# A change to a kernel

A Trainium2 kernel in raw Bass. Each change is traced through the code before it is run; then its result is given, and at the end why.

## The inputs

From the reference program:

~~~python
D_MODEL = 1024
BATCH = 1
SEQ = 512
DEPTH = 1
CHUNK = 64
POOL_WIDTH = D_MODEL // 2
POOL_GROUPS = 4
POOL_GROUP_DIM = POOL_WIDTH // POOL_GROUPS
POOL_WINDOWS = (2, 4, 8, 16)
CONV_WIDTH = D_MODEL // 2
CONV_K = 31
D_FF = 4 * D_MODEL
IN_COLS = POOL_WIDTH + 2 * CONV_WIDTH + 2 * D_MODEL
EPS = 1e-6
NSA_HEADS = 8
NSA_KV_GROUPS = 2
NSA_HPG = NSA_HEADS // NSA_KV_GROUPS
NSA_HEAD_DIM = 64
N_NSA_BRANCH = 3
CMP_LEN = 32
CMP_STRIDE = 16
CMP_HIDDEN = 128
SLC_LEN = 64
SLC_TOPK = 16
WINDOW = 512
Q_BLOCK = 128
FORCE_SCORE = 1.0e4
GLA_HEADS = 4
GLA_DK = 64
GLA_DV = 128
GLA_GATE_RANK = 16
GLA_GATE_TAU = 16.0
GLA_CHUNK = 64
ROPE_THETA = 500000.0
ROPE_DIM = NSA_HEAD_DIM // 4
D_FF_2 = (8 * D_MODEL + 3 * 256 - 1) // (3 * 256) * 256
NEG_INF = -1e30
NSA_Q_COLS = NSA_HEADS * NSA_HEAD_DIM
NSA_KV_COLS = N_NSA_BRANCH * 2 * NSA_KV_GROUPS * NSA_HEAD_DIM
NSA_GATE_COLS = NSA_HEADS * N_NSA_BRANCH
GLA_QK_COLS = GLA_HEADS * GLA_DK
GLA_V_COLS = GLA_HEADS * GLA_DV
def setup_inputs(seed=0):
    out = dict(first_inputs(seed))
    for name, value in second_inputs(seed + 1).items():
        if name != "x":
            out[name + "_2"] = value
    return out
def setup_inputs(seed=0):
    import zlib
    import numpy as np
    out = dict(_drawn_inputs(seed))
    spreads = {}
    factors = {'conv_b': 2.851,
     'conv_ln_b': 5.95,
     'norm_mix_2': 6.48,
     'cmp_pe_k_2': 8.0,
     'cmp_pe_v_2': 38.038,
     'cmp_k_w1_2': 3.97,
     'cmp_k_w2_2': 4.038,
     'gla_gate_b_2': 5.708,
     'gla_norm_2': 8.0,
     'norm_ffn_2': 17.057}
    for name, (base, spread) in spreads.items():
        noise = np.random.default_rng([zlib.crc32(name.encode()), seed]).standard_normal(out[name].shape)
        drawn = base * np.exp(spread * noise) if base else spread * noise
        out[name] = jnp.asarray(drawn.astype(out[name].dtype))
    for name, factor in factors.items():
        out[name] = (out[name] * factor).astype(out[name].dtype)
    return out
~~~

## The kernel

This version passes the check below. Parts that the changes do not touch are left out, as marked.

~~~python
import itertools
import numpy as np
import concourse.bass as bass
from concourse import mybir
from contextlib import ExitStack
P = 128
T = 512
D = 1024
KT = D // P
TT = T // P
POOL_G = 4
CONV_K = 31
# ... lines 13 to 75 left out
def build(nc, a, out):
# ... lines 77 to 79 left out
    def at(name, shape, dt, kb):
        return nc.alloc_sbuf_tensor_at(name, [P] + shape, dt, offset=16512 + int(kb * KB))
# ... lines 82 to 89 left out
    CB = 96
    IDENT = at("ident", [P], f32, CB)
# ... lines 92 to 101 left out
    SB = 105
    SQ = [at(f"sq{i}", [T], f32, SB + 2 * i) for i in range(2)]
    HS = [at(f"h_now{i}", [T], f32, SB + 4 + 2 * i) for i in range(2)]
    SQA, RS, RSTD = (at(n, [T], f32, SB + 8 + 2 * j) for j, n in enumerate(("sq_sum", "root", "rstd")))
    ROOTR, RSTDR = at("root_rows", [P], f32, SB + 10), at("rstd_rows", [P], f32, SB + 10.5)
# ... lines 107 to 124 left out
    SG = [at(f"glu_tanh{i}", [T], f32, SB + 4 + 2 * i) for i in range(2)]
# ... lines 126 to 131 left out
    RL = [at(f"relu{i}", [T], f32, SB + 4 + 2 * i) for i in range(2)]
    SMRAW, SMLO = at("small_raw", [KT, P], f32, SB + 4), at("small_lo", [KT, P], f32r, SB + 4)
    SMHI = at("small_hi", [KT, P], f32r, R1 + 82)
    UHI, ULO = at("u_hi", [KT, T], f32r, R1), at("u_lo", [KT, T], f32r, R1 + 16)
    FF = [at(f"f_now{i}", [T], f32, SB + 2 * i) for i in range(2)]
    G = [nc.alloc_psum_tensor(f"gemm{i}", [P, T], f32) for i in range(4)]
    M = [nc.alloc_psum_tensor(f"misc{i}", [P, T], f32) for i in range(4)]
    ctx = ExitStack()
    sems = {}
    def S(name):
        if name not in sems:
            sems[name] = ctx.enter_context(nc.semaphore(name))
        return sems[name]
# ... lines 145 to 150 left out
            [("small", 1, 1), ("gla", 6, 2), ("nsa", 5, 2), ("merge_b", 4, 2), ("merge_a", 4, 2), ("branch2", 4, 4), ("wout", 4, 2),
             ("fup0", 8, 2), ("fup1", 8, 2), ("fdown0", 4, 2), ("fup2", 6, 2), ("fdown1", 4, 2), ("fdown2", 3, 2), ("fdown_end", 1, 4)]:
        PH[name] = (s_at, n, b_at, bps)
        s_at, b_at = s_at + n, b_at + n * bps
    N_SLABS = s_at
    BLOCKS_BEFORE = []
    for s0, n, b0, bps in PH.values():
        BLOCKS_BEFORE += [b0 + j * bps for j in range(n)]
    BLOCKS_BEFORE.append(b_at)
    PIECES = [4 if PH["nsa"][0] + 3 <= s < PH["nsa"][0] + 5 else 3 if PH["branch2"][0] <= s < PH["branch2"][0] + 4 else 2
              for s in range(N_SLABS)]
    def raw_full(s):
        if s in EARLY:
            return S(f"up_raw_ready{EARLY[s]}"), 32
        return raw_ready[SLOT[s]], 16 * sum(PIECES[x] for x in range(s + 1) if x not in EARLY and SLOT[x] == SLOT[s])
    def wide(t):
        return t[:].rearrange("p k c -> p (k c)").rearrange("p (k c) -> p k c", c=2 * SLAB)
    def evac_at(m, i=0, per=0):
        return evac[m % 4], m // 4 + 2 + i * (per // 4)
    EARLY = {PH["up0"][0] + 1: 0, PH["up0"][0] + 2: 1, PH["small"][0]: 2}
    SLABS_AT = [3 if s == PH["up0"][0] else 2 if s == PH["small"][0] + 1 else 1 for s in range(N_SLABS)]
    EARLY_RAW, EARLY_HI, EARLY_LO = UPRAW + [SMRAW], UPHI + [SMHI], UPLO + [SMLO]
    RING_SLABS = [s for s in range(N_SLABS) if s not in EARLY]
    SLOT = {s: r % RING for r, s in enumerate(RING_SLABS)}
    PREV = {s: RING_SLABS[r - RING] for r, s in enumerate(RING_SLABS) if r >= RING}
    def raw_of(s):
        return EARLY_RAW[EARLY[s]] if s in EARLY else RAW[SLOT[s]]
    def hi_of(s):
        return EARLY_HI[EARLY[s]] if s in EARLY else WHI[SLOT[s]]
    def lo_of(s):
        return EARLY_LO[EARLY[s]] if s in EARLY else WLO[SLOT[s]]
    def part(t, s):
        if s == PH["small"][0]:
            return t[:, :, 0:P]
        return t[:, 0:6, :] if s >= PH["fdown2"][0] else t[:]
    def col(name, j=0, h=False):
        return PV[:, ROW0[name] + j:ROW0[name] + j + 1]
    def tiles(ap):
        return ap.rearrange("(k p) c -> p k c", p=P)
    w_in, w_po, w_co, w_o = (tiles(a[n][0]) for n in ("w_in", "w_pool_out", "w_conv_out", "w_o"))
    w_up, w_down = tiles(a["w_up"][0]), tiles(a["w_down"][0])
    ds = bass.ds
    block = ctx.enter_context(nc.Block())
    CONST_DMAS = 4
    ONEB, GTH, GATES = at("one", [1], f32, CB + 8), at("gate_tanh_small", [TT, 24], f32, CB + 8.125), at("gates", [TT, 24], f32, CB + 8.5)
    EL = at("gla_chunk_decay", [2, TT], f32, CB + 8.875)
    W1 = [at(f"cmp_w1_{i}", [16, P], f32, R1 + 8 * i) for i in range(2)]
    A = at("gla_attn", [GLA_H, T], f32, R1 + 16)
    OSB = at("gla_out", [GLA_H, T], f32, R1 + 16)
    RG = at("gla_gate", [GLA_H, T], f32, R1 + 24)
    QG, KG = at("q_gla", [2, T], f32, R1 + 32), at("k_gla", [2, T], f32, R1 + 36)
    VG = at("v_gla", [TT, GLA_H, GLA_DV], f32, R1 + 40)
    CUM, SMALL = at("log_decay", [2, T], f32, R1 + 48), at("lr_and_gates", [T], f32, R1 + 52)
    LEVM = at("level_masks", [LEVELS + 1, P], mybir.dt.uint8, R1 + 54)
    LEV32 = at("level_masks32", [LEVELS + 1, P], f32, R1 + 55)
    QL, KL = at("q_level", [2, T], f32, R1 + 55), at("k_level", [2, T], f32, R1 + 59)
    QLS, KLS = [at("q_level_even", [2, T], f32, R1), QL], [at("k_level_even", [2, T], f32, R1 + 4), KL]
    RESET = at("chunk_start", [T], f32, R1 + 59)
    RS4 = at("gla_roots", [T], f32, R1 + 56)
    SQH = [SQ[0][:], SQ[1][:], KL[:, 0, :], KL[:, 1, :]]
    ONE32 = at("one_32nd", [P], f32, CB + 6.5)
    ST = at("gla_state", [2, 3, GLA_DV], f32, R1 + 63)
    KTOK = at("k_tokens", [TT, GLA_H * GLA_DK], f32, SB + 4)
    VS = [at(f"v_stage{i}", [T], f32, SB + 10 + 2 * i) for i in range(2)]
    QR, QT = at("q_raw", [4, T], f32, R1 + 66), at("q_rope", [4, T], f32, R1 + 32)
    KR, VT = at("k_rope", [2, T], f32, R1 + 74), at("v_tokens", [2, TT, P], f32, R1 + 78)
    RAWC = at("kv_cmp_raw", [2, T], f32, R1 + 82)
    RK = at("k_swapped", [2, T], f32, SB + 10)
    COS, SIN = at("cos", [T], f32, SB + 8), at("sin", [T], f32, R1 + 86)
    OBHI, OBLO = at("ob_hi", [4, T], f32r, R1 + 40), at("ob_lo", [4, T], f32r, R1 + 48)
    WINDOWS_DONE = (0 + 1 + 2 + 3) + 3 + 16
    ZP = at("cmp_windows", [2, 16, 2 * 32], f32, R1 + 48)
    PES = at("cmp_positions_swapped", [2, 16], f32, R1 + 58)
    VBD = at("v_cmp_blocks", [2, 4 * HD], f32, R1 + 82)
    W2 = [at(f"cmp_w2_{i}", [HD], f32, CB + 6 + 0.25 * i) for i in range(2)]
    HT, HX = at("cmp_tanh", [P], f32, R1 + 64.5), at("cmp_hidden", [P], f32, R1 + 65)
    HXT, KC = at("cmp_hidden_T", [4, 32], f32, R1 + 65.5), at("k_cmp", [32], f32, R1 + 60)
# ... lines 228 to 233 stand in the diff
    FS = [at(f"o_factor{i}", [2], f32, R1 + 86.5 + 0.0625 * i) for i in range(2)]
    OAHI, OALO = at("oa_hi", [4, T], f32r, R1 + 66), at("oa_lo", [4, T], f32r, R1 + 56)
    FG = [at(f"ffn_now{i}", [T], f32, R1 + 82 + 2 * i) for i in range(2)]
    OTK = at("out_tokens", [TT, D], f32, R1)
    XG = at("x_gained", [KT, T], f32, R1 + 16)
    ROOT_TOK, RSTD_TOK = at("out_root", [TT], f32, SB + 12), at("out_rstd", [TT], f32, SB + 12.5)
    SQE = at("end_squares", [2, T], f32, R1 + 82)
    END, HALF = PH["fdown_end"][2], T // 2
    GE = [G[(END + q) % 4] for q in range(4)]
    OUT_BANKS = [M[0], M[1], M[2], GE[0], GE[1], M[0], M[1], M[2]]
    OUT_AT = [1, 2, 3, 4, 5, 7, 6, 8]
    MEAN_BANKS = [M[3], GE[2]]
    X_BANKS = G + M[1:4] + [G[2]]
    X_ORDER = (2, 0, 1, 3, 4, 5, 6, 7)
    read = [S(f"misc_read{i}") for i in range(4)]
    STEPS = 8 * TT
# ... lines 250 to 256 stand in the diff
    SIDE = [slice(0, HALF), slice(HALF, T)]
    FFN_ROOT, FFN_RSTD = 5, 3
    @block.sync
    def _(sp):
        for t in range(TT):
            sp.dma_start(XTOK[:, t, :], a["x"][0, t * P:(t + 1) * P, :]).then_inc(S(f"x_loaded{t}"), 16)
        def load(s, pieces):
            assert len(pieces) == PIECES[s]
            if s in EARLY:
                if s == PH["small"][0]:
                    sp.wait_ge(S("fhi_ready"), 4 * KT)
                else:
                    sp.wait_ge(S("block_full"), PH["wo"][2])
                for dst, src in pieces:
                    sp.dma_start(dst, src).then_inc(S(f"up_raw_ready{EARLY[s]}"), 16)
                return
            if s in PREV:
                sp.wait_ge(S("lo_done"), PREV[s] + 1)
            for dst, src in pieces:
                sp.dma_start(dst, src).then_inc(raw_ready[SLOT[s]], 16)
        def halves(s, w, k0, c0, kts=KT):
            h, raw = kts // 2, raw_of(s)
            return [(raw[:, 0:h, :], w[:, k0:k0 + h, c0:c0 + SLAB]),
                    (raw[:, h:kts, :], w[:, k0 + h:k0 + kts, c0:c0 + SLAB])]
        def run(name, w, k0=0, c0=0, kts=KT):
            s0, n = PH[name][0:2]
            for j in range(n):
                load(s0 + j, halves(s0 + j, w, k0, c0 + SLAB * j, kts))
        for c in range(CC):
            raw = raw_of(c)
            load(c, [(raw[:, :, 0:P], w_in[:, :, 512 + c * P:512 + (c + 1) * P]),
                     (raw[:, :, P:SLAB], w_in[:, :, 1024 + c * P:1024 + (c + 1) * P])])
            if c == 1:
                for dst, src in [(RECIP[:], a["c_recip"].rearrange("p (g n) -> p g n", n=16)),
                                 (CAUS32[:], a["c_causal"]),
                                 (CMPM32[:], a["c_cmp_mask"].rearrange("p (t n) -> p t n", n=32)),
                                 (W2G[0:16, :], a["gla_gate_w2_2"][0])]:
                    sp.dma_start(dst, src).then_inc(S("consts_loaded"), 16)
                sp.dma_start(POOLW[:], a["pool_w"][0].rearrange("g c d -> c g d")).then_inc(S("pool_w_loaded"), 16)
        for j in range(2):
            load(4 + j, halves(4 + j, w_in, 0, SLAB * j))
        for j in range(8):
            load(6 + j, halves(6 + j, w_in, 0, 1536 + SLAB * j))
        for name, w in (("pool_out", w_po), ("conv_out", w_co)):
            for j in range(2):
                s = PH[name][0] + j
                load(s, [(wide(raw_of(s))[:, k:k + 2, :], w[:, k:k + 2, 2 * SLAB * j:2 * SLAB * (j + 1)]) for k in (0, 2)])
        run("wo", w_o)
        for ch in range(4):
            run(f"up{ch}", w_up, c0=1024 * ch)
            if ch:
                run(f"down{ch - 1}", w_down, k0=KT * (ch - 1))
        run("down3", w_down, k0=KT * 3)
        w_2 = tiles(a["w_in_2"][0])
        s0 = PH["small"][0]
        raw = raw_of(s0)
        load(s0, [(raw[:, :, 0:32], w_2[:, :, C2_LR:C2_LR + 32]),
                  (raw[:, :, 32:P], w_2[:, :, C2_GATE:C2_GATE + 96])])
        for j, c0 in enumerate((C2_QG, C2_KG, C2_VG, C2_VG + SLAB, C2_RG, C2_RG + SLAB,
                                C2_KV, C2_KV + SLAB, C2_KV + 2 * SLAB)):
            load(s0 + 1 + j, halves(s0 + 1 + j, w_2, 0, c0))
        for j in range(2):
            raw = raw_of(s0 + 10 + j)
            load(s0 + 10 + j, [(raw[:, :, :].rearrange("p k (b g d) -> p k b g d", b=2, g=2)[:, :, b, g, :],
                                w_2[:, :, g * 4 * HD + (2 * j + b) * HD:g * 4 * HD + (2 * j + b + 1) * HD])
                               for b in range(2) for g in range(2)])
        s0 = PH["merge_b"][0]
        for j, q in enumerate((2, 3, 0, 1)):
            if j == 3:
                mk = BLOCKS_BEFORE[PH["nsa"][0]]
                sp.wait_ge(S("swap_zeroed"), 2)
                for k in (2, 4, 6, 7, 8, 9):
                    sp.wait_ge(*evac_at(mk + k))
                for swapped, x in ((RK, KR), (QT, QR)):
                    for base in (0, HD):
                        for half in (0, 8):
# ... lines 333 to 363 left out
    def _(pe):
        def gemm(s, m, kts, col0, hi, lo, ready=None):
            pe.wait_ge(evac[m % 4], m // 4 + 1)
            bank, first = G[m % 4], True
            for n, kt in enumerate(kts):
                if ready:
                    ready(n)
                for w, x in ((hi_of, hi), (hi_of, lo), (lo_of, hi)):
                    last = n == len(kts) - 1 and w is lo_of
                    mm = nc.tensor.matmul(bank[:], w(s)[:, kt, col0:col0 + P], x(n), start=first, stop=last)
# ... lines 374 to 414 left out
        def spread_rstd(bank, n):
            pe.wait_ge(S("rows_inverted"), n)
            for j in range(TT):
                mm = nc.tensor.matmul(bank[:, j * P:(j + 1) * P], SEL[:, j:j + 1].broadcast_to([P, P]), RSTDR[:], start=True, stop=True)
# ... lines 419 to 484 left out
        def end_by_halves(name, hi, lo, q, first, last):
            s, m = PH[name][0] + 3, PH[name][2] + 6 + q % 2
            bank = G[m % 4] if q < 2 else M[q]
            if first == 0 and q < 2:
                pe.wait_ge(evac[m % 4], m // 4 + 1)
            for n in range(first, last):
                w, x = ((hi_of, hi), (hi_of, lo), (lo_of, hi))[n % 3]
                mm = nc.tensor.matmul(bank[:, 0:HALF], w(s)[:, n // 3, P * (q % 2):P * (q % 2) + P], x[:, n // 3, SIDE[q // 2]],
# ... lines 493 to 503 left out
        def half_spread(half, bank):
            rows = slice(64 * half, 64 * half + 64)
            for j in range(2):
                mm = nc.tensor.matmul(bank[:, j * P:(j + 1) * P], SEL[rows, 2 * half + j:2 * half + j + 1].broadcast_to([64, P]),
# ... lines 508 to 580 left out
        misc = [Count(x) for x in read]
        def take(b):
            if misc[b].n or misc[b].extra:
                misc[b].wait(pe)
            misc[b].n += 1
            return M[b]
# ... lines 587 to 629 left out
        b1 = take(1)
        for t in range(TT):
            mm = nc.tensor.transpose(b1[:, t * 64:t * 64 + 64], SMALL[0:64, t * P:(t + 1) * P], IDENT[0:64, 0:64])
        mm.then_inc(S("gates_T"), 1)
        for j in range(2):
            nc.tensor.matmul(take(2 + j)[:], W2G[0:16, j * P:(j + 1) * P], SMALL[0:16, :], start=True, stop=True).then_inc(S("decay_in"), 1)
        slab(s0 + 2, h(UHI), h(ULO))
        slab(s0 + 3, h(HHI), h(HLO), ready=h_ready(hlo))
        def to_tokens(src, bank, sem):
            for t in range(TT):
                mm = nc.tensor.transpose(bank[:, t * P:(t + 1) * P], src[:, t * P:(t + 1) * P], IDENT[:])
            mm.then_inc(S(sem), 1)
        def v_head(hd):
            pe.wait_ge(*evac_at(BLOCKS_BEFORE[s0 + 3] + hd))
            to_tokens(VS[hd % 2], take(hd), "v_T")
# ... lines 645 to 651 left out
        def level(l):
# ... lines 653 to 656 left out
            for j in range(2):
                banks = take(2 * j), take(2 * j + 1)
# ... lines 659 to 671 left out
        def v_branch(i):
            pe.wait_ge(*evac_at(BLOCKS_BEFORE[s0 + 7] + 3 + 2 * i))
            to_tokens(VS[i], take(0), "vb_T")
# ... lines 675 to 685 left out
        for j in range(2):
            to_tokens(KL[:, j, :], take(j), "k_T")
# ... lines 688 to 690 left out
        for j in range(2):
            bank = take(2 + j)
            for c in range(3):
                for q in range(2):
                    hd = 2 * j + q
                    mm = nc.tensor.matmul(bank[q * 64:q * 64 + 64, c * P:(c + 1) * P], KTOK[:, c, hd * 64:hd * 64 + 64],
# ... lines 697 to 702 left out
        for j in range(2):
            banks = take(2 * j), take(2 * j + 1)
# ... lines 705 to 716 left out
        for hd in range(GLA_H):
            pe.wait_ge(S("gla_sq_ready"), hd + 1)
            bank = take(0) if hd == 0 else bank
            nc.tensor.matmul(bank[32 * hd:32 * hd + 32, :], INV[128][:, 0:32], SQH[hd], start=True, stop=True).then_inc(S("gla_mean"), 1)
        gate_block(2)
        pe.wait_ge(S("gla_rstd"), 1)
        for hd in range(GLA_H):
            nc.tensor.matmul(take((hd + 1) % 4)[:], ONE32[32 * hd:32 * hd + 32, :], RS4[32 * hd:32 * hd + 32, :],
# ... lines 725 to 730 left out
        bank = take(2)
        for j in range(16):
            for kv in range(2):
                mm = nc.tensor.matmul(bank[64 * kv:64 * kv + 64, 0:P], ZP[:, kv, j, :], W1[kv][:, j, :], start=j == 0, stop=j == 15)
# ... lines 735 to 744 left out
                mm = nc.tensor.matmul(G[m % 4][:], w(s)[:, n // 3, P * b:P * b + P], y[:, n // 3, :], start=n == 0, stop=n == 23)
            if last == 24:
                mm.then_inc(S("block_full"), 1)
        misc[2].wait(pe)
        nc.tensor.transpose(take(3)[:, 0:P], HX[:], IDENT[:]).then_inc(S("hidden_T"), 1)
        gate_part(6, 0, 8)
        misc[3].wait(pe)
        bank = take(0)
        for g in range(2):
            mm = nc.tensor.matmul(bank[64 * g:64 * g + 64, 0:N_CMP], W2[0][:], HXT[:, g, 0:N_CMP], start=True, stop=True)
        mm.then_inc(S("kc_full"), 1)
        bank = take(1)
        for g in range(2):
            mm = nc.tensor.matmul(bank[0:32, 64 * g:64 * g + 64], HXT[:, 2 + g, :], W2[1][:], start=True, stop=True)
        mm.then_inc(S("vc_full"), 1)
        gate_part(6, 8, 12)
        misc[0].wait(pe)
        pe.wait_ge(S("masks_ready"), 1)
        banks = take(2), take(3)
        for g in range(2):
            nc.tensor.matmul(banks[g][:].rearrange("p (t h n) -> p t h n", h=4, n=32), IDENTB[:],
                             CMPMB[:].unsqueeze(2).broadcast_to([P, TT, 4, 32]), start=True, stop=False)
        for t in range(TT):
            for q in range(4):
                o = P * t + 32 * q
                for g in range(2):
                    mm = nc.tensor.matmul(banks[g][:, o:o + N_CMP], QR[64 * g:64 * g + 64, q, t * P:(t + 1) * P],
                                          KC[64 * g:64 * g + 64, 0:N_CMP], start=False, stop=t == TT - 1 and q == 3)
                    if t == TT - 1 and q == 3:
                        mm.then_inc(S("cmp_scores"), 1)
        gate_part(6, 12, 24)
        gate_block(7)
        pe.wait_ge(S("cmp_scaled"), 2)
        for t in range(TT):
            bank = take(t // 2) if t % 2 == 0 else bank
            for g in range(2):
                mm = nc.tensor.transpose(bank[:, (2 * (t % 2) + g) * P:(2 * (t % 2) + g + 1) * P],
                                         PC[:].rearrange("p t h n -> p t (h n)")[:, t, P * g:P * (g + 1)], IDENT[:])
            mm.then_inc(S("probs_T_full"), 1)
        sM, _, mM, _ = PH["merge_a"]
        def gate_matmuls(first, last):
            for x in range(first, last):
                bl, kt, n = x // 24, x % 24 // 3, x % 3
                m, s = mM + bl, sM + bl // 2
                if x % 48 == 0:
                    pe.wait_ge(S("lo_done"), s + 1)
                if x % 24 == 0:
                    if bl < 2:
                        for b in range(mM - 4, mM):
                            if b % 4 == bl:
                                pe.wait_ge(*evac_at(b))
                    else:
                        pe.wait_ge(*evac_at(m - 2))
                w, y = ((hi_of, HHI), (hi_of, HLO), (lo_of, HHI))[n]
                mm = nc.tensor.matmul(G[bl % 2][:], w(s)[:, kt, P * (bl % 2):P * (bl % 2) + P], y[:, kt, :],
                                      start=x % 24 == 0, stop=x % 24 == 23)
                if x % 24 == 23:
                    mm.then_inc(S("block_full"), 1)
        def scores(step):
            t, i, q = step // 8, step % 8 // 4, step % 4
            banks, w = SCORE[step % 2], t * P
            if step >= 2:
                pe.wait_ge(S("exp_done"), 2 * step - 2)
            for g in range(2):
                nc.tensor.matmul(banks[g][:, w:w + P], IDENTB[:], CAUSB[:], start=True, stop=False)
            if t:
                for g in range(2):
                    rows = slice(64 * g, 64 * g + 64)
                    nc.tensor.matmul(banks[g][:, 0:w], QT[rows, q, w:w + P], KR[rows, i, 0:w], start=False, stop=False)
            for g in range(2):
                rows = slice(64 * g, 64 * g + 64)
                nc.tensor.matmul(banks[g][:, w:w + P], QT[rows, q, w:w + P], KR[rows, i, w:w + P],
                                 start=False, stop=True).then_inc(S("scores_full"), 1)
        def transpose_probs(step, g):
            t, q = step // 8, step % 4
            pe.wait_ge(S("probs_scaled"), 2 * step + g + 1)
            bank = take(PT_BANK[step][g])
# ... lines 822 to 827 stand in the diff
            else:
                take(3)
            for q in range(4):
                for g in range(2):
                    nc.tensor.matmul(M[3][HD * g:HD * g + HD, q * P:(q + 1) * P], VBD[:, g, HD * q:HD * q + HD],
                                     PCT[t // 2][:, 2 * (t % 2) + g, :], start=q == 0, stop=False)
        def values(step):
            t, i, q = step // 8, step % 8 // 4, step % 4
            misc[2].wait(pe)
            misc[0].wait(pe)
            for kb in range(t + 1):
                for g in range(2):
                    mm = nc.tensor.matmul(M[3][HD * g:HD * g + HD, q * P:(q + 1) * P], VT[:, i, kb, g * HD:g * HD + HD],
                                          PT[g][:, kb * P:(kb + 1) * P], start=False, stop=step % 8 == 7 and kb == t)
            mm.then_inc(S("pv_done"), 1)
        pe.wait_ge(S("ropes_ready"), 6)
        gate_matmuls(0, GATE_AHEAD)
        misc[0].wait(pe)
        misc[1].wait(pe)
        scores(0)
        for b in range(mM - 4, mM):
            if b % 4 >= 2:
                pe.wait_ge(*evac_at(b))
# ... lines 851 to 860 stand in the diff
            values(step)
        gate_matmuls(GATE_DONE[STEPS], 8 * 24)
        pe.wait_ge(S("oa_lo_ready"), TT)
        s0, _, b0, _ = PH["branch2"]
        for j in range(4):
            pe.wait_ge(S("lo_done"), s0 + j + 1)
            for b in range(4):
                if j == 0 and b in (1, 2):
                    pe.wait_ge(*evac_at(mM + 5 + b))
                hi, lo = ((OAHI, OALO), (OBHI, OBLO))[b % 2]
                gemm(s0 + j, b0 + 4 * j + b, range(4 * (b % 2), 4 * (b % 2) + 4), P * (b // 2), h(hi), h(lo))
        run("wout", h(HHI), h(HLO), ready=h_ready(H2 + KT))
        fbase = H2 + 2 * KT
        s0, _, b0, _ = PH["fup0"]
        pe.wait_ge(S("lo_done"), s0 + 1)
        def fup_part(b, k):
            for n, (w, x) in enumerate(((hi_of, NHI), (hi_of, NLO), (lo_of, NHI))):
                mm = nc.tensor.matmul(G[(b0 + b) % 4][:], w(s0)[:, k, P * b:P * b + P], x[:, k, :],
                                      start=k == 0 and n == 0, stop=k == KT - 1 and n == 2)
            return mm
        for b in range(2):
            pe.wait_ge(evac[(b0 + b) % 4], (b0 + b) // 4 + 1)
            for k in range(KT - 1):
                pe.wait_ge(S("ffn_in_lo"), k + 1)
                fup_part(b, k)
        pe.wait_ge(S("ffn_in_lo"), KT)
        for b in range(2):
            fup_part(b, KT - 1).then_inc(S("block_full"), 1)
        pe.wait_ge(S("sq_added"), 3 * KT)
        mean_rows(SQA[:], True, False)
        pe.wait_ge(S("ysq_ready"), 2 * KT)
        mean_rows(SQ[1][:], False, True).then_inc(S("mean_ready"), 1)
        pe.wait_ge(S("lo_done"), s0 + 2)
        gemm(s0 + 1, b0 + 2, range(KT), 0, h(NHI), h(NLO), lambda n: spread_rstd(M[1], FFN_ROOT) if n == 3 else None)
        gemm(s0 + 1, b0 + 3, range(KT), P, h(NHI), h(NLO))
        run("fup0", h(NHI), h(NLO), lo_slab=2, slabs=6)
        run("fup1", h(NHI), h(NLO))
        run("fdown0", h(EHI[0]), h(ELO[0]), ready=h_ready(fbase))
        run("fup2", h(NHI), h(NLO))
        run("fdown1", h(EHI[1]), h(ELO[1]), ready=h_ready(fbase + KT))
        run("fdown2", h(EHI[0]), h(ELO[0]), kts=range(6), ready=h_ready(fbase + 2 * KT))
        def end_block(q):
            half, b = q // 2, q % 2
            pe.wait_ge(evac[(END + q) % 4], (END + q) // 4 + 1)
            cols = slice(half * HALF, (half + 1) * HALF)
            for k in range(6):
                for n, (w, x) in enumerate(((hi_of, EHI[0]), (hi_of, ELO[0]), (lo_of, EHI[0]))):
                    mm = nc.tensor.matmul(GE[q][:, 0:HALF], w(N_SLABS - 1)[:, k, P * b:P * b + P], x[:, k, cols],
                                          start=k == 0 and n == 0, stop=k == 5 and n == 2)
            mm.then_inc(S("block_full"), 1)
        def end_mean(half, src, start, stop):
            for t in range(2):
                tok = slice((2 * half + t) * P, (2 * half + t + 1) * P)
                mm = nc.tensor.matmul(MEAN_BANKS[half][:, t:t + 1], src[:, tok], INV[1024][:, 0:1],
                                      start=start and t == 0, stop=stop and t == 1)
            return mm
        def out_cols(t, ks):
            for k in ks:
                mm = nc.tensor.transpose(OUT_BANKS[2 * t + k // 4][:, (k % 4) * P:(k % 4 + 1) * P], XG[:, k, t * P:(t + 1) * P], IDENT[:])
            if k % 4 == 3:
                mm.then_inc(S("out_T"), 1)
        pe.wait_ge(S("lo_done"), N_SLABS)
        for q in range(3):
            end_block(q)
        pe.wait_ge(S("x_gained"), 6)
        pe.wait_ge(S("end_gained"), 2)
        pe.wait_ge(*evac_at(END))
        pe.wait_ge(*evac_at(END + 1))
        out_cols(0, range(0, 4))
        out_cols(0, range(4, 8))
        pe.wait_ge(S("sq_added"), 4 * KT + 1)
        end_mean(0, SQA[:], True, True).then_inc(S("mean_ready"), 1)
        out_cols(1, range(0, 4))
        out_cols(1, range(4, 8))
        end_block(3)
        pe.wait_ge(*evac_at(END + 2))
        end_mean(1, SQA[:], True, False)
# ... lines 938 to 952 left out
    def _(act):
# ... lines 954 to 1189 left out
        A_(GTH[:], M[1][:, 0:TT * 64].rearrange("p (t n) -> p t n", n=64)[:, :, 32:56], ACT.Tanh, scale=0.5).then_inc(read[1], 1)
        for j in range(2):
            act.wait_ge(read[2 + j], 1)
# ... lines 1193 to 1206 left out
        def v_out(hd):
            act.wait_ge(S("v_T"), hd + 1)
            A_(VG[:, :, hd, :], M[hd][:].rearrange("p (c d) -> p c d", d=P), ACT.Copy).then_inc(read[hd], 1)
# ... lines 1210 to 1238 left out
        for k in range(7):
            for i in range(2):
                if k == 4 + 2 * i:
                    act.wait_ge(S("vb_T"), i + 1)
                    A_(VT[:, i, :, :], M[0][:].rearrange("p (c d) -> p c d", d=P), ACT.Copy).then_inc(read[0], 1)
# ... lines 1244 to 1267 left out
        for j in range(2):
            act.wait_ge(S("k_T"), j + 1)
            A_(KTOK[:, :, j * P:(j + 1) * P], M[j][:].rearrange("p (c d) -> p c d", d=P), ACT.Copy).then_inc(read[j], 1)
# ... lines 1271 to 1274 left out
        for hd in range(GLA_H):
            A_(OSB[:, hd, :], M[hd][:], ACT.Copy).then_inc(read[hd], 1)
        for hd in range(GLA_H):
            act.wait_ge(read[hd], (13, 12, 12, 12)[hd])
            A_(SQH[hd], OSB[:, hd, :], ACT.Square).then_inc(S("gla_sq_ready"), 1)
        act.wait_ge(S("gla_mean"), GLA_H)
        A_(RS4[:], M[0][:], ACT.Sqrt, bias=EPSB[:]).then_inc(read[0], 1)
# ... lines 1282 to 1291 left out
        A_(HXT[:].rearrange("p k n -> p (k n)"), M[3][:, 0:P], ACT.Copy).then_inc(read[3], 1)
# ... lines 1293 to 1296 left out
        for g in range(2):
            act.wait_ge(read[2 + g], 15)
            x = PC[:, :, 4 * g:4 * g + 4, :]
            A_(x, x, ACT.Exp).then_inc(S("cmp_probs"), 1)
        for p in range(2):
            act.wait_ge(S("probs_T_full"), 2 * (p + 1))
            A_(PCT[p][:], M[p][:].rearrange("p (c d) -> p c d", d=P), ACT.Copy).then_inc(read[p], 1)
# ... lines 1304 to 1309 left out
        def probs(step):
            t, q = step // 8, step % 4
            w = (t + 1) * P
            for g in range(2):
                act.wait_ge(S("neg_ready"), 2 * step + g + 1)
                if step >= 2:
                    act.wait_ge(S("probs_T_full"), 2 * step + 1 + g)
                A_(PB[q % 2][:, g, 0:w], SCORE[step % 2][g][:, 0:w], ACT.Exp, bias=NG[q % 2][:, g:g + 1],
                   accum_out=SUM[q % 2][:, g:g + 1]).then_inc(S("exp_done"), 1)
        def scale_probs(step):
            t, q = step // 8, step % 4
            act.wait_ge(S("factor_ready"), step + 1)
            for g in range(2):
                x = PB[q % 2][:, g, 0:(t + 1) * P]
                A_(x, x, ACT.Copy, scale=FS[q % 2][:, g:g + 1]).then_inc(S("probs_scaled"), 1)
# ... lines 1325 to 1330 left out
        for step in range(STEPS):
            if step + 1 < STEPS:
# ... lines 1333 to 1335 left out
            if step + 2 < STEPS:
# ... lines 1337 to 1345 left out
        for bl in range(8):
            if BLOCK_STEP[bl] + 1 >= STEPS:
# ... lines 1348 to 1422 left out
    def _(dve):
        V = nc.vector
# ... lines 1425 to 1431 left out
        step = Count(S("vector_step"))
# ... lines 1433 to 1462 left out
        V.tensor_copy(IDENT[:], SETUP[:, 0, :]).then_inc(S("ident_copied"), 1)
# ... lines 1464 to 1498 left out
        V.tensor_copy(IDENTB[:], IDENT[:])
# ... lines 1500 to 1645 left out
        def scaled_half(half, k, gain="norm_mix_post"):
            bank, sem = ((M[1], "y_left"), (M[2], "y_scaled"))[half]
            y = Y[:, k, SIDE[half]]
            V.scalar_tensor_tensor(y, y, col(gain, k), bank[:, 0:HALF], MUL, MUL).then_inc(S(sem), 1)
# ... lines 1650 to 1763 left out
        dve.wait_ge(read[1], 1)
        V.tensor_scalar(GATES[:], GTH[:], 0.5, 0.5, MUL, ADD).then_inc(S("gates_ready"), 1)
        dve.wait_ge(S("masks_small"), 1)
        for j in range(2):
            dve.wait_ge(S("decay_in"), j + 1)
            V.tensor_scalar(QL[:, j, :], M[2 + j][:], col("gla_gate_b_2", j), None, ADD).then_inc(read[2 + j], 1)
# ... lines 1770 to 1798 left out
        def pick(l):
            for hd in range(GLA_H):
                dve.wait_ge(S("level_full"), 4 * l + hd + 1)
                V.copy_predicated(chunks(A[:, hd, :]), LEVM[:, l:l + 1, :].broadcast_to([P, TT, P]), chunks(M[hd][:])).then_inc(read[hd], 1)
# ... lines 1803 to 1826 left out
        for j in range(2):
# ... lines 1828 to 1831 left out
            step.inc(V.scalar_tensor_tensor(ST[:, j, 1, :], ST[:, j, 0, :], EL[:, j, 1:2], u[:, P:2 * P], MUL, ADD))
            step.wait(dve)
            V.scalar_tensor_tensor(ST[:, j, 2, :], ST[:, j, 1, :], EL[:, j, 2:3], u[:, 2 * P:3 * P], MUL, ADD).then_inc(read[2 + j], 1)
        split(13)
        step.inc(V.memset(ONE32[:], 1.0 / 32))
        def rope(n):
            dst, swapped = (KR[:, n, :], RK[:, n, :]) if n < 2 else (QT[:, n - 2, :], QT[:, n - 2, :])
            V.tensor_tensor(swapped, swapped, SIN[:], MUL).then_inc(S("sin_ready"), 1)
            dve.wait_ge(S("cos_ready"), n + 1)
            dve.wait_ge(S("sin_ready"), n + 1)
            V.tensor_tensor(dst, swapped, HS[n % 2][:], ADD).then_inc(S("ropes_ready"), 1)
        dve.wait_ge(read[0], 14)
        step.wait(dve)
        V.reciprocal(RS4[:], RS4[:]).then_inc(S("gla_rstd"), 1)
        dve.wait_ge(S("rope_loaded"), 32)
        dve.wait_ge(S("swapped"), 16 * 8)
        for n in range(2):
            rope(n)
        split(14)
        for hd in range(GLA_H):
            b = (hd + 1) % 4
            dve.wait_ge(S("gla_rstd_full"), hd + 1)
            V.scalar_tensor_tensor(OSB[:, hd, :], OSB[:, hd, :], col("gla_norm_2"), M[b][:], MUL, MUL).then_inc(read[b], 1)
            dve.wait_ge(read[b], (15, 13, 13, 13)[b])
            V.tensor_tensor(OSB[:, hd, :], OSB[:, hd, :], RG[:, hd, :], MUL).then_inc(S("ob_ready"), 1)
        rope(2)
        rope(3)
        split(15)
        rope(4)
        dve.wait_ge(S("hidden_tanh"), 1)
        V.scalar_tensor_tensor(HX[:], HT[:], 1.0, M[2][:, 0:P], ADD, MUL).then_inc(read[2], 1)
        rope(5)
        dve.wait_ge(S("kc_full"), 1)
        V.tensor_scalar(KC[:, 0:N_CMP], M[0][:, 0:N_CMP], 0.5, None, MUL).then_inc(read[0], 1)
        dve.wait_ge(S("vc_full"), 1)
        dve.wait_ge(S("blocks_zero"), 1)
        for g in range(2):
            for q in range(4):
                ins = V.tensor_scalar(VBD[32 * q:32 * q + 32, g, HD * q:HD * q + HD], M[1][0:32, HD * g:HD * g + HD], 0.5, None, MUL)
        ins.then_inc(read[1], 1)
        for hd in range(GLA_H):
            dve.wait_ge(S("ob_hi_ready"), hd + 1)
            V.scalar_tensor_tensor(OBLO[:, hd, :], OSB[:, hd, :], 0.5, f(OBHI[:, hd, :]), MUL, SUB).then_inc(S("ob_lo_ready"), 1)
        for g in range(2):
            x = M[2 + g][:].rearrange("p (t h n) -> p t h n", h=4, n=32)
            mx = MXC[:, 16 * g:16 * g + 16].rearrange("p (t h) -> p t h", h=4)
            dve.wait_ge(S("cmp_scores"), g + 1)
            step.inc(V.reduce_max(mx, x, AX.X))
            step.wait(dve)
            step.inc(V.tensor_scalar(mx, mx, -1e29, None, MAX))
            step.wait(dve)
            V.tensor_tensor(PC[:, :, 4 * g:4 * g + 4, :], x, mx.unsqueeze(3).broadcast_to([P, TT, 4, 32]), SUB).then_inc(read[2 + g], 1)
        for g in range(2):
            sm = SMC[:, 16 * g:16 * g + 16].rearrange("p (t h) -> p t h", h=4)
            dve.wait_ge(S("cmp_probs"), g + 1)
            step.inc(V.reduce_sum(sm, PC[:, :, 4 * g:4 * g + 4, :], AX.X))
            step.wait(dve)
            step.inc(V.tensor_scalar(sm, sm, 1e-30, None, MAX))
            step.wait(dve)
            step.inc(V.reciprocal(sm, sm))
            step.wait(dve)
            step.inc(V.tensor_tensor(FC[:].rearrange("p (t h) -> p t h", h=HEADS)[:, :, 4 * g:4 * g + 4], sm,
                                     GATES[:, :, 12 * g:12 * g + 12:3], MUL))
        for g in range(2):
            x = PC[:, :, 4 * g:4 * g + 4, :]
            step.wait(dve, 1 - g)
            V.tensor_tensor(x, x, FC[:].rearrange("p (t h) -> p t h", h=HEADS)[:, :, 4 * g:4 * g + 4].unsqueeze(3).broadcast_to([P, TT, 4, 32]),
                            MUL).then_inc(S("cmp_scaled"), 1)
        split(16)
        def row_max(s):
            w = (s // 8 + 1) * P
            for g in range(2):
                dve.wait_ge(S("scores_full"), 2 * s + g + 1)
                V.reduce_max(NG[s % 2][:, g:g + 1], SCORE[s % 2][g][:, 0:w], AX.X, negate=True).then_inc(S("neg_ready"), 1)
        def probs_copy(s, g):
            w = (s // 8 + 1) * P
# ... lines 1908 to 1913 stand in the diff
            step.inc(V.reciprocal(FS[q % 2][:], SUM[q % 2][:]))
            step.wait(dve)
            V.tensor_tensor(FS[q % 2][:], FS[q % 2][:], GATES[:, t, 3 * q + 1 + i:24:12], MUL).then_inc(S("factor_ready"), 1)
        def oa_lo(t):
            dve.wait_ge(S("oa_hi_ready"), t + 1)
            cols = slice(t * P, (t + 1) * P)
            V.tensor_tensor(OALO[:, :, cols], M[3][:].rearrange("p (q n) -> p q n", n=P), f(OAHI[:, :, cols]), SUB).then_inc(S("oa_lo_ready"), 1)
        row_max(0)
# ... lines 1922 to 1933 stand in the diff
        dve.wait_ge(S("lo_done"), PH["branch2"][0] + 1)
        merge("branch2", 4 * KT, 0.5)
        def add_to_x(j, m, i):
            full(m, i, 4)
            x = XT[:, j + 4 * i, :]
            V.tensor_tensor(x, x, G[m % 4][:], ADD).then_inc(evac[m % 4], 1)
        def ffn_in_lo(k):
            dve.wait_ge(S("ffn_in_hi"), k + 1)
            V.scalar_tensor_tensor(NLO[:, k, :], XT[:, k, :], col("norm_ffn_2", k), f(NHI[:, k, :]), MUL, SUB).then_inc(S("ffn_in_lo"), 1)
        s0, _, b0, _ = PH["wout"]
        for k in range(KT):
            if k % 2 == 0:
                split_lo(s0 + k // 2 + 1)
            if k == KT - 1:
                split_lo(s0 + 5)
            add_to_x(k, b0 + k, 0)
            if k:
                ffn_in_lo(k - 1)
        ffn_in_lo(KT - 1)
        invert_rows(FFN_ROOT)
        split_lo(PH["fup0"][0] + 2)
        dve.wait_ge(S("mlp_rstd"), FFN_RSTD)
        fbase = H2 + 2 * KT
        fstep = Count(S("ffn_step"))
        def gate_up(name, ch):
            s0, n, b0, _ = PH[name]
            for i in range(n // 2):
                for j in range(2):
                    if s0 + j + 2 * i > PH["fup0"][0] + 1:
                        split_lo(s0 + j + 1 + 2 * i)
                    for b in range(2):
                        m = b0 + 2 * j + b
                        full(m, i, 4)
                        if j == 0:
                            V.tensor_tensor(HS[b][:], G[m % 4][:], RSTD[:], MUL).then_inc(evac[m % 4], 1)
                            dve.wait_ge(S("ffn_tanh"), KT * ch + b + 1 + 2 * i)
                            fstep.inc(V.scalar_tensor_tensor(HS[b][:], SQ[b][:], 1.0, HS[b][:], ADD, MUL))
                            fstep.wait(dve)
                            fstep.inc(V.tensor_tensor(HS[b][:], HS[b][:], RSTD[:], MUL))
                        else:
                            k = KT * ch + b
                            fstep.wait(dve)
                            dve.wait_ge(S("hlo_ready"), fbase + k - 1 + 2 * i)
                            V.tensor_tensor(FG[b][:], HS[b][:], G[m % 4][:], MUL).then_inc(evac[m % 4], 1)
                            dve.wait_ge(S("fhi_ready"), F2 + k + 1 + 2 * i)
                            V.scalar_tensor_tensor(ELO[ch % 2][:, b + 2 * i, :], FG[b][:], 0.5,
                                                   f(EHI[ch % 2][:, b + 2 * i, :]), MUL, SUB).then_inc(S("hlo_ready"), 1)
        gate_up("fup0", 0)
        gate_up("fup1", 1)
        run("fdown0", add_to_x)
        gate_up("fup2", 2)
        run("fdown1", add_to_x)
        s0, _, b0, _ = PH["fdown2"]
        for j in range(3):
            split_lo(s0 + j + 1)
            for b in range(2):
                add_to_x(2 * j + b, b0 + 2 * j + b, 0)
        def end_add(q):
            full(END + q)
            k, cols = 6 + q % 2, slice(q // 2 * HALF, (q // 2 + 1) * HALF)
            V.tensor_tensor(XT[:, k, cols], XT[:, k, cols], GE[q][:, 0:HALF], ADD).then_inc(evac[(END + q) % 4], 1)
            dve.wait_ge(*evac_at(END + q))
            V.tensor_scalar(XG[:, k, cols], XT[:, k, cols], col("norm_final_2", k), None, MUL).then_inc(S("end_gained"), 1)
        def out_left(half):
            dve.wait_ge(S("out_rooted"), half + 1)
            V.reciprocal(RSTD_TOK[:, 2 * half:2 * half + 2], ROOT_TOK[:, 2 * half:2 * half + 2]).then_inc(S("out_inverted"), 1)
            dve.wait_ge(S("out_inverted"), half + 1)
            for t in (2 * half, 2 * half + 1):
                dve.wait_ge(S("out_T"), OUT_AT[2 * t])
                V.tensor_scalar(OTK[:, t, 0:T], OUT_BANKS[2 * t][:], RSTD_TOK[:, t:t + 1], None, MUL).then_inc(S("out_left"), 1)
        for q in range(3):
            end_add(q)
        out_left(0)
        end_add(3)
        out_left(1)
    @block.gpsimd
    def _(pool):
# ... lines 2011 to 2165 left out
~~~

## The check

Each version is built for the chip and then run in the instruction-level simulator with its race detector on. The run must end, and the outputs must be finite and agree with the reference within bounds. A version can fail by a data race, a semaphore race, a deadlock, NaN or inf, wrong values, a read of memory that it has not written, or a refusal by the build. The simulator fills memory that was never written with NaN and refuses most reads of bytes that still belong to an earlier tile.

## Change 1, to the kernel above

~~~diff
--- before.py
+++ after.py
@@ -228,6 +228,7 @@
     PC, PCT = at("p_cmp", [TT, HEADS, 32], f32, SB), [at(f"p_cmp_T{p}", [TT, P], f32, (R1 + 84, SB + 12)[p]) for p in range(2)]
     PB = [at(f"probs{i}", [2, T], f32, SB + 4 * i) for i in range(2)]
     PT = [at(f"probs_T{i}", [T], f32, SB + 8 + 2 * i) for i in range(2)]
+    PTB = at("probs_T_both", [2, T], f32, SB + 8)
     MXC, SMC, FC = (at(n, [TT * HEADS], f32, R1 + 86 + 0.125 * j) for j, n in enumerate(("cmp_max", "cmp_sum", "cmp_factor")))
     NG = [at(f"neg_max{i}", [2], f32, R1 + 86.625 + 0.0625 * i) for i in range(2)]
     SUM = [at(f"row_sum{i}", [2], f32, R1 + 86.75 + 0.0625 * i) for i in range(2)]
@@ -250,7 +251,8 @@
     SCORE = [M[0:2], G[2:4]]
     PT_BANK = [(2, 2)] * (STEPS - 2) + [(2, 0)] * 2
     GATE_AHEAD, GATE_FIRST, GATE_LAST = 5, 17, 16
-    SHARES = [0] + list(itertools.accumulate(2 if s and s % 8 == 0 else 1 for s in range(STEPS)))
+    BOTH = 2 * 8
+    SHARES = [0] + list(itertools.accumulate((3 if s == 8 else 2 - 2 * (s % 2)) if s < BOTH else 2 if s % 8 == 0 else 1 for s in range(STEPS)))
     GATE_DONE = [GATE_FIRST + (8 * 24 - GATE_FIRST - GATE_LAST) * n // SHARES[-1] for n in SHARES]
     BLOCK_STEP = [next((n for n in range(STEPS) if GATE_DONE[n + 1] >= 24 * (bl + 1)), STEPS) for bl in range(8)]
     H2, F2 = 7 * KT, 4 * KT
@@ -822,6 +824,14 @@
             for kb in range(t + 1):
                 mm = nc.tensor.transpose(bank[:, kb * P:(kb + 1) * P], PB[q % 2][:, g, kb * P:(kb + 1) * P], IDENT[:])
             mm.then_inc(S("probs_T_full"), 1)
+        def transpose_both(step):
+            t, q = step // 8, step % 4
+            pe.wait_ge(S("probs_scaled"), 2 * step + 2)
+            bank = take(2)
+            for g in range(2):
+                for kb in range(t + 1):
+                    mm = nc.tensor.transpose(bank[:, (2 * g + kb) * P:(2 * g + kb + 1) * P], PB[q % 2][:, g, kb * P:(kb + 1) * P], IDENT[:])
+            mm.then_inc(S("probs_T_full"), 2)
         def cmp_values(t):
             if t:
                 pe.wait_ge(S("oa_lo_ready"), t)
@@ -851,10 +861,14 @@
         scores(1)
         gate_matmuls(GATE_AHEAD, GATE_DONE[0])
         for step in range(STEPS):
-            transpose_probs(step, 0)
-            if step + 2 < STEPS:
+            if step < BOTH:
+                transpose_both(step)
                 scores(step + 2)
-            transpose_probs(step, 1)
+            else:
+                transpose_probs(step, 0)
+                if step + 2 < STEPS:
+                    scores(step + 2)
+                transpose_probs(step, 1)
             gate_matmuls(GATE_DONE[step], GATE_DONE[step + 1])
             if step % 8 == 0:
                 cmp_values(step // 8)
@@ -1908,6 +1922,10 @@
             dve.wait_ge(S("probs_T_full"), 4 + 2 * s + g + 1)
             b = PT_BANK[s][g]
             V.tensor_copy(PT[g][:, 0:w], M[b][:, 0:w]).then_inc(read[b], 1)
+        def both_copy(s):
+            w = (s // 8 + 1) * P
+            dve.wait_ge(S("probs_T_full"), 4 + 2 * s + 2)
+            V.tensor_copy(PTB[:, :, 0:w], M[2][:].rearrange("p (g n) -> p g n", g=2)[:, :, 0:w]).then_inc(read[2], 1)
         def factor(s):
             t, i, q = s // 8, s % 8 // 4, s % 4
             dve.wait_ge(S("exp_done"), 2 * s + 2)
@@ -1922,12 +1940,16 @@
         row_max(1)
         factor(0)
         for s in range(STEPS):
-            probs_copy(s, 0)
+            if s < BOTH:
+                both_copy(s)
+            else:
+                probs_copy(s, 0)
             if s + 1 < STEPS:
                 factor(s + 1)
             if s and s % 8 == 0:
                 oa_lo(s // 8 - 1)
-            probs_copy(s, 1)
+            if s >= BOTH:
+                probs_copy(s, 1)
             if s + 2 < STEPS:
                 row_max(s + 2)
         oa_lo(TT - 1)
~~~

### Trace

1. Hunks in order.
 - New name `PTB`, `[2, T]` f32 at SB+8.
 - `BOTH = 16`; `SHARES` changes for steps below 16, which feeds `GATE_DONE` and `BLOCK_STEP`.
 - PE gains `transpose_both`: one `take(2)`, up to four 128-column blocks in M[2], `probs_T_full` raised by 2.
 - The PE loop uses it for steps 0 to 15, followed by `scores(step + 2)`.
 - DVE gains `both_copy`: M[2] into `PTB`, one `read[2]` increment.
 - The DVE loop uses it for s below 16 and drops both `probs_copy` calls there.

2. Do `PTB` and `PT` name the same bytes? `PT[i]` sits at SB+8+2i with T f32 = 2048 bytes, so it covers SB+8..10 and SB+10..12. `PTB` is 2·512·4 = 4096 bytes at SB+8. `PTB[:, 0, :]` is `PT[0]` and `PTB[:, 1, :]` is `PT[1]`. `values` reads `PT[g][:, kb * P:...]`, and `both_copy` writes columns 0:w of each half. At t=1, w=256 and kb is 0 or 1, so every byte read has been written. These are fixed-address allocations, so the bytes agree. `PB[1]` ends at SB+8 and `PCT[1]` starts at SB+12: no new overlap.

3. PSUM layout. The write goes to `(2 * g + kb) * P`. At t=0, g=0 lands at 0..128 and g=1 at 256..384. At t=1 the blocks are 0, 128, 256 and 384, ending at 512, exactly one 2 KiB bank. The copy views M[2] as `(g n)` with g=2, n=256, and takes 0:w. At t=0 the unread columns 128..256 are never touched. Source and destination are both [128, 2, w]. The Vector instruction has one PSUM input and an SBUF output, which is legal. If each transpose carries a first flag, it clears written bits and not data. Nothing accumulates in M[2], so the earlier blocks survive.

4. `probs_T_full` values. The four compressed-probability increments leave 4. Step 0 takes it to 6, step 7 to 20, step 15 to 36.
 - `both_copy(0)` waits 6, `both_copy(7)` waits 4+14+2 = 20, `both_copy(15)` waits 36.
 - Step 16 returns to single increments: `probs_copy(16, 0)` waits 37, `probs_copy(16, 1)` waits 38.
 - ACT's `probs(2)` waits 5 and 6, both met by the jump 4 to 6. `probs(17)` waits 35 and 36, both met after step 15.
 No threshold is met before its data: the jump sits on the last transpose, and PE matmuls complete in program order.

5. Is an increment of 2 on a matmul legal? The Trainium skill's overview lists compute semaphores as incrementing by 1, against 16 for DMA. All other visible compute increments are 1. The skill names no builder refusal. Taken strictly, that line is a warning, and no printed line closes it. It stays open as the main build risk.

6. `read[2]` bookkeeping. Each `transpose_both` calls `take(2)` once, and each `both_copy` raises `read[2]` once. At step 1, `take(2)` waits for `both_copy(0)`, so the Vector read of M[2] ends before PE writes the bank. That also rules out a bank collision. At step 16, `take(2)` waits for `both_copy(15)`, then `transpose_probs(16, 1)` waits for `probs_copy(16, 0)`. Fixed waits such as `act.wait_ge(read[2 + g], 15)` come before attention, so their counts do not move. Any fixed later wait on `read[2]` would lie in lines left out. The total is 16 lower than before.

7. RAW and WAR on the copied probabilities. `values(s)` does `misc[2].wait(pe)`, which covers `both_copy(s)` and so both halves. Could `both_copy(s)` overwrite data that `values(s-1)` still reads? PE issues `values(s-1)` before `transpose_both(s)`, and the copy waits for the last transpose of step s. PE completion order closes it. At s=0 the copy waits 6, where the old first copy waited 5, so earlier users of SB+8..12 are ordered at least as strongly. On `PB`, PE waits `probs_scaled` for 2·step+2: 2 at step 0, 32 at step 15, so both groups are scaled.

8. Is there a cycle among the engines? At step 0, `transpose_both(0)` needs scaling of step 0, which needs `factor(0)`, issued ahead of the loop. `scores(2)` waits `exp_done` 2, already implied by scaled step-0 probabilities. DVE then runs `both_copy(0)`, `factor(1)` (`exp_done` 4) and `row_max(2)`. At step 8, DVE does `both_copy(8)`, `factor(9)` and `oa_lo(0)`. PE reaches `cmp_values(1)`, which waits `oa_lo_ready` 1, only after issuing `transpose_both(8)` and `scores(10)`. `oa_lo(0)` needs the finished values of step 7 through ACT's copy. At step 15, `scores(17)` is issued before the old form resumes. No cycle appears in printed lines. The ACT loop's exact order is left out.

9. Gate shares. For s below 16: seven even steps at 2, s=8 at 3, odd steps 0, which gives 17. Steps 16 to 31 give 14 + 2·2 = 18. The total is 35, the same as before, and cumulative values agree after every odd step. `GATE_DONE` begins 17, 26, 26, 35, 35, 44, 44, 53, 53, 66, 66, 76 and ends at 176, so all matmuls are issued once. An odd step's range is empty, which is harmless.

10. `BLOCK_STEP`. Block 0 (24) finishes in step 0 instead of 1, and block 2 (72) in step 10 instead of 11. Block 1 stays at step 6 (53), block 3 at 16, block 4 at 20. Block 2 now starts at x=48 in step 6 rather than step 7. It waits for `evac_at` of block 0, which finished at step 0 and has ample lead. Block 3 starts at x=72 in step 10 and waits for block 1, finished at step 6. The `lo_done` wait for the second merge_a slab also arrives one step earlier; its producer is in lines left out, but it is a semaphore wait, so early arrival only stalls unless that producer follows later PE work. ACT's list is computed from the same `BLOCK_STEP`.

11. Weighing. Addresses, bank layout, thresholds, take counts and gate totals all agree. The riskiest new access is the single write of `PTB` over both `PT` halves, closed by `dve.wait_ge(S("probs_T_full"), 4 + 2 * s + 2)` together with PE order after `values(s-1)`. What remains is the increment of 2 on a matmul and the unseen ACT and Pool pacing. A pass is expected, with a build refusal or a hang as the lesser possibilities.

Verdict before the run: it passes the check (chance of passing: 82 in 100).

### Result

The version read memory that it had not written, or went out of bounds.

~~~text
RuntimeError: Attempt to read data for sbuf tensor probs_T0_179 (id: 135) accessed memory that's potentially conflicting with
  - probs_T_both_181 (line 81, 
~~~

## Trying a fix

The message says that a read through `probs_T0` meets bytes held by `probs_T_both`; it is cut after "line 81, ". `PT[0]` starts at SB+8 and takes 2 KiB; `PTB` starts at the same place and takes 4 KiB. In step 0 `both_copy(0)` writes the bytes as `PTB`, then `values(0)` reads `PT[0]`. Equal addresses do not make the two allocations one tensor, so trace step 2 draws the wrong conclusion. The copy into `PTB` set this off. `PT[1]` has the same slip at SB+10. The repair needs one handle for writer and reader: `values` must read `PTB[:, g, ...]`. From step 16 `probs_copy` would still write `PT[g]`, giving the reverse conflict, so it must write `PTB` too. Using `PTB` throughout keeps the single wide copy.

~~~diff
--- before.py
+++ after.py
@@ -849,5 +849,5 @@
                 for g in range(2):
                     mm = nc.tensor.matmul(M[3][HD * g:HD * g + HD, q * P:(q + 1) * P], VT[:, i, kb, g * HD:g * HD + HD],
-                                          PT[g][:, kb * P:(kb + 1) * P], start=False, stop=step % 8 == 7 and kb == t)
+                                          PTB[:, g, kb * P:(kb + 1) * P], start=False, stop=step % 8 == 7 and kb == t)
             mm.then_inc(S("pv_done"), 1)
         pe.wait_ge(S("ropes_ready"), 6)
@@ -1922,5 +1922,5 @@
             dve.wait_ge(S("probs_T_full"), 4 + 2 * s + g + 1)
             b = PT_BANK[s][g]
-            V.tensor_copy(PT[g][:, 0:w], M[b][:, 0:w]).then_inc(read[b], 1)
+            V.tensor_copy(PTB[:, g, 0:w], M[b][:, 0:w]).then_inc(read[b], 1)
         def both_copy(s):
             w = (s // 8 + 1) * P
~~~

Both printed writers and the printed reader now name `PTB`, so no read crosses allocations. Group g and columns select the same bytes as before, and every wait and count is unchanged. The printed code leaves `PT` declared but unused. The run had stopped at an early read, so a later fault could still show: the `read[2]` total is 16 lower, and the gate shares move blocks relative to unprinted ACT and Pool code. Those counts look likely to follow the shared lists, so a pass is expected. Chance of passing: 87 in 100.

The patched version passed the check.

The pass confirms one handle for the copies and `values`, and that the increment of 2 builds; it was not run on a chip. The patch only quiets the check: the instructions, bytes and waits stay the same. No overlap and no part of the change is given up. Neither edit was tested alone. The forecast's "Those counts look likely to follow the shared lists" guessed at left-out lines, and no message shows how early the read was.

## Why change 1 failed

The rule comes from the stated check: it refuses most reads of bytes that still belong to another tensor, even at the same address. Before the change, `probs_copy` wrote `PT[g]` and `values` read that same name.

On a chip both names mean the same bytes, and `misc[2].wait(pe)` orders the copy before the read. The code thus points to a checker-only objection; a chip was not run.

The trace in hindsight. Step 2 went wrong. It concluded "These are fixed-address allocations, so the bytes agree." That shows that the addresses match, but assumes that the checker compares addresses alone. The diff showed a second `at(...)` call and `both_copy` writing the new name, while `values`, which no hunk changes, reads the other. Step 7 met the same pair again and tested only ordering. Step 11 named this overlap as the riskiest access and closed it with a semaphore wait, which cannot change which tensor owns the bytes.

Step 5 left the increment of 2 open as "the main build risk". The patched version keeps `mm.then_inc(S("probs_T_full"), 2)`, so the builder did not refuse it. The counts in steps 4, 6, 9 and 10 recompute correctly.

To carry over. When a change adds a second fixed-address tensor over existing bytes and moves only the writer to it, check that every reader of the bytes it wrote uses that tensor or a view of it. Equal addresses and a correct wait do not satisfy this checker.
